# A change to a kernel

A Trainium2 kernel in raw Bass. Each change is traced through the code before it is run; then its result is given, and at the end why.

## The inputs

From the reference program:

~~~python
D_MODEL = 1024
BATCH = 1
SEQ = 512
DEPTH = 1
HGRN_KDIM = 128
HGRN_VDIM = 128
HGRN_HEADS = D_MODEL // HGRN_KDIM
HGRN_WIDTH = HGRN_HEADS * HGRN_KDIM
GLA_CHUNK = 64
SG_CHUNK = 128
SG_GROUP_CH = 128
SG_GROUPS = D_MODEL // SG_GROUP_CH
SG_WIDTH = SG_GROUPS * SG_GROUP_CH
IN_SPLITS = (HGRN_WIDTH, HGRN_WIDTH, HGRN_WIDTH, HGRN_WIDTH, HGRN_WIDTH,
             SG_WIDTH, SG_WIDTH, SG_WIDTH, D_MODEL, D_MODEL)
IN_WIDTH = 5 * HGRN_WIDTH + 3 * SG_WIDTH + 2 * D_MODEL
RMS_EPS = 1e-6
LN_EPS = 1e-5
LB_FLOOR = 1e-20
CHUNK = 64
MIX_WIDTH = D_MODEL
POOL_WIDTH = MIX_WIDTH // 2
POOL_WINDOWS = (2, 4, 8, 16)
POOL_GROUP = POOL_WIDTH // len(POOL_WINDOWS)
ATTN_HEADS = 8
HEAD_DIM = (MIX_WIDTH - POOL_WIDTH) // ATTN_HEADS
ATTN_WIDTH = ATTN_HEADS * HEAD_DIM
IDX_HEADS = 8
IDX_DIM = 64
TOPK_MAX = 256
Q_BLOCK = 128
ROPE_THETA = 10000.0
MEM_TOKENS = 256
MEM_HEADS = 4
MEM_HEAD_DIM = 128
MEM_WIDTH = MEM_HEADS * MEM_HEAD_DIM
N_GROUPS = 4
EXPERTS_PER_GROUP = 8
def setup_inputs(seed=0):
    out = dict(first_inputs(seed))
    for name, value in second_inputs(seed + 1).items():
        if name != "x":
            out[name + "_2"] = value
    return out
def setup_inputs(seed=0):
    import zlib
    import numpy as np
    out = dict(_drawn_inputs(seed))
    spreads = {}
    factors = {'ln_b': 3.783,
     'q_norm_2': 5.612,
     'k_norm_2': 4.76,
     'idx_k_norm_2': 3.475,
     'xattn_norm_2': 5.247,
     'mem_norm_2': 4.311,
     'xattn_q_norm_2': 5.267,
     'xattn_k_norm_2': 7.776,
     'router_group_b_2': 19.16,
     'router_expert_b_2': 35.247,
     'ffn_norm_2': 8.0}
    for name, (base, spread) in spreads.items():
        noise = np.random.default_rng([zlib.crc32(name.encode()), seed]).standard_normal(out[name].shape)
        drawn = base * np.exp(spread * noise) if base else spread * noise
        out[name] = __import__('jax').numpy.asarray(drawn.astype(out[name].dtype))
    for name, factor in factors.items():
        out[name] = (out[name] * factor).astype(out[name].dtype)
    return out
~~~

## The kernel

This version passes the check below. Parts that the changes do not touch are left out, as marked.

~~~python
from contextlib import ExitStack
import numpy as np
import concourse.bass as bass
from concourse import mybir
ALU = mybir.AluOpType
ACT = mybir.ActivationFunctionType
AX_X = mybir.AxisListType.X
F32 = mybir.dt.float32
I32 = mybir.dt.int32
P = 128
T = 512
D = 1024
KT = D // P
NB = T // P
# ... lines 15 to 23 left out
MEM = 256
FF = 256
EXPERTS = 32
EPG = 8
CAP = 64
PAIRS = EXPERTS // 2
SLOT_ROUNDS = T // CAP
# ... lines 31 to 65 left out
def slot_value(unit):
    kind, n = unit
    if kind == "p":
        return 16 * (n // QKV + 1)
    if kind == "v":
        return 16 * (n // 4 + 1)
    slot, before = UG_SLOT[unit]
# ... lines 73 to 78 stand in the diff
    def __call__(self, ins):
        ins.then_inc(self.sem, 1)
        self.n += 1
# ... lines 82 to 86 left out
def flat(ap):
    return ap.rearrange("p a c -> p (a c)")
class Core:
    def __init__(self, nc, ctx, dram):
        self.nc, self.ctx, self.dram = nc, ctx, dram
        self.names = 0
        self.scope, self.held = ExitStack(), []
# ... lines 94 to 101 stand in the diff
        self.held.append(handle)
        return handle
    def recycle(self):
        runs = []
        for n in sorted(h.num for h in self.held):
            if runs and runs[-1][1] == n:
                runs[-1][1] = n + 1
            else:
                runs.append([n, n + 1])
        with self.nc.Block() as block:
            @block.gpsimd
            def _(pool):
                for a, b in runs:
                    pool.sem_clear(range(a, b))
        self.scope.close()
        self.scope, self.held = ExitStack(), []
    def slot(self, j):
        return self.W[:, j, :].rearrange("p (k c) -> p k c", c=P)
    def first_tiles(self, name, slots, kt=KT):
        def issue(sp, free):
            for i, j in enumerate(slots):
                free(j)
                sp.dma_start(self.W[:, j, 0:kt * P], self.dram[name][i]).then_inc(self.w_in[j], 16)
        return issue
    def first_group(self, name, n):
        def issue(sp, free):
            for j in range(n):
                free(j)
                sp.dma_start(self.W[:, j, :], self.dram[name][0:1, :, j, :].rearrange("h p c -> p (h c)"))\
                    .then_inc(self.w_in[j], 16)
        return issue
    def whole(self, name, base, n, c):
        def issue(sp, free):
            free(base + n - 1)
# ... lines 136 to 172 stand in the diff
    nc, dram = core.nc, core.dram
    core.ones = ctx.enter_context(nc.sbuf_tensor("ones", [P, P], F32))
    core.ident = ctx.enter_context(nc.sbuf_tensor("ident", [P, P], F32))
    core.cols = ctx.enter_context(nc.sbuf_tensor("cols", [P, NCOLS], F32))
    core.eps = ctx.enter_context(nc.sbuf_tensor("eps", [P, 3], F32))
    core.spare = ctx.enter_context(nc.sbuf_tensor("spare", [P, 4], F32))
    core.xT = ctx.enter_context(nc.sbuf_tensor("xT", [P, KT, T], F32))
    core.hT = ctx.enter_context(nc.sbuf_tensor("hT", [P, KT, T], F32))
    loaded = core.sem("constants_loaded")
    with nc.Block() as block:
        @block.sync
        def _(sp):
            sp.dma_start(core.xT[:], dram["xT"][:]).then_inc(loaded, 16)
# ... lines 186 to 195 left out
def col(core, name, k=0):
    c = COLS[name] + k
    return core.cols[:, c:c + 1]
def rms_norm(core, src, dst, kt, n, weight, ahead=()):
    nc = core.nc
    sq_ready, sum_ready, rs_ready = core.sem("sq_ready"), core.sem("sum_ready"), core.sem("rs_ready")
    with (nc.sbuf_tensor(f"sq{core.names}", [P, kt, n], F32) as sq,
          nc.sbuf_tensor(f"rs{core.names}", [P, n], F32) as rs,
          nc.psum_tensor(f"sum{core.names}", [P, 512], F32) as total, nc.Block() as block):
# ... lines 205 to 209 left out
        def _(act):
            nc.scalar.preload_act_table_set(LN_EXP)
            for k in range(kt):
                nc.scalar.activation(sq[:, k], src[:, k], ACT.Square).then_inc(sq_ready, 1)
# ... lines 214 to 217 left out
            nc.scalar.activation(rs[:], rs[:], ACT.Exp, scale=-0.5).then_inc(rs_ready, 1)
# ... lines 219 to 230 left out
def gla_stage(core, yaT, vg, uT, gT):
    nc, dram, hT = core.nc, core.dram, core.hT
    F_, B_, Q_, G_, V_ = range(QKV)
    scale = float(P) ** -0.5
    with ExitStack() as ctx:
        def sb(name, shape, dt=F32):
            return ctx.enter_context(nc.sbuf_tensor("gla_" + name, shape, dt))
        def ps(name, shape):
            return ctx.enter_context(nc.psum_tensor("gla_" + name, shape, F32))
# ... lines 240 to 254 left out
        S = sb("states", [P, 6, P])
        ed = sb("edge_decay", [P, 2, NB])
        sq = sb("sq", [P, T])
        rs = sq
# ... lines 259 to 269 left out
        proj_done, evac = core.sem("proj_done"), core.sem("evacuated")
# ... lines 271 to 279 left out
        w0 = list(core.w_n)
        with nc.Block() as block:
# ... lines 282 to 535 left out
            def operands(dve, i, chain, previous, exponents_next, sums_next):
# ... lines 537 to 551 left out
                def level_log(l):
                    half = P >> (l + 1)
# ... lines 554 to 562 left out
                def level_scale(l):
                    half = P >> (l + 1)
# ... lines 565 to 675 left out
def blend_stage(core, yaT, vg, uT, gT, mT, xr, ahead=()):
    nc, dram, hT = core.nc, core.dram, core.hT
    with ExitStack() as ctx:
        def sb(name, shape):
            return ctx.enter_context(nc.sbuf_tensor("bl_" + name, shape, F32))
# ... lines 681 to 692 left out
        w0 = list(core.w_n)
        TILES = 4 * KT
        FIRST_MIX = 6
        with nc.Block() as block:
# ... lines 697 to 709 left out
            def merge_tile(pe, m):
# ... lines 711 to 717 left out
                src = hT if m % 2 == 0 else yaT if m < 2 * KT else uT
# ... lines 719 to 803 left out
def residual_stage(core, name, kt, src, x_from=None):
    nc, dram = core.nc, core.dram
    w = dram[name]
    J = 4
    with nc.psum_tensor(name + "_p", [P, J, 512], F32) as pp, nc.Block() as block:
        done, added = [core.sem("proj") for _ in range(J)], core.sem("added")
        w0 = list(core.w_n)
# ... lines 811 to 836 left out
def residual_norm_stage(core, name, src, weight, x_from=None, first=None, rs1=None, scale=None, mem=None, before=(),
                        ahead=()):
    nc, dram, xT = core.nc, core.dram, core.xT
    w = dram[name]
    J = 4
    with ExitStack() as ctx:
        def sb(n, shape):
            return ctx.enter_context(nc.sbuf_tensor(f"rn_{n}{core.names}", shape, F32))
        def ps(n, shape):
            return ctx.enter_context(nc.psum_tensor(f"rn_p_{n}{core.names}", shape, F32))
        sq, acc, accw, rs = sb("sq", [P, 2, T]), sb("acc", [P, T]), sb("acc_w", [P, T]), sb("rs", [P, T])
# ... lines 848 to 856 left out
        w0 = list(core.w_n)
# ... lines 858 to 966 left out
def mid_stage(core, bias, v2, y2, y2T, qkT, u, ahead=()):
    nc, dram, hT = core.nc, core.dram, core.hT
# ... lines 969 to 971 left out
    with ExitStack() as ctx:
        def sb(n, shape):
            return ctx.enter_context(nc.sbuf_tensor("mid_" + n, shape, F32))
        def ps(n, shape):
            return ctx.enter_context(nc.psum_tensor("mid_p_" + n, shape, F32))
# ... lines 977 to 980 left out
        zk, sq, rs, tmp = sb("zk", [P, T]), sb("sq", [P, 2, T]), sb("rs", [P, 4, T]), sb("tmp", [P, T])
        rel, acc, best = sb("rel", [P, 3, T]), [sb(f"acc_{b}", [P, (b + 1) * P]) for b in (1, 2, 3)], sb("best", [P, 3, 8])
        pw, pp, pss, pr = ps("proj", [P, 2, 512]), ps("score", [P, 3, 512]), ps("sum", [P, 512]), ps("rot", [P, 2, 512])
        aux, proj_done, proj_out, sq_done, ss_done, rs_done, zn_done, dup_done, rot_done, rot_used, out_done = (
# ... lines 985 to 988 left out
        w0 = list(core.w_n)
# ... lines 990 to 993 left out
        filled = [16, 16, 16, 16, 32, *[16] * 8, *[48] * NB, 32, 32]
# ... lines 995 to 1206 left out
    for j, n in enumerate((48, 16, 16, 16, 32, 32, *[16] * 6)):
        core.w_n[j] += n
def cross_stage(core, qT, kT, v, oT, ahead=()):
    nc, hT = core.nc, core.hT
    H, MB = 4, MEM // P
    scale = float(P) ** -0.5
    with ExitStack() as ctx:
        def sb(n, shape):
# ... lines 1215 to 1221 stand in the diff
        q_done, sq_done, ss_done, rs_done, zn_done, s_done, nm_done, p_done, n_done, t_done, t_out, o_done, y_out, dch, ach = (
            core.sem("cr_" + n) for n in ("q", "squares", "sums", "rs", "q_normed", "scores", "negmax", "probs", "normed",
                                          "turned", "turned_out", "o_done", "y_out", "dve_chain", "act_chain"))
        w0 = list(core.w_n)
        with nc.Block() as block:
# ... lines 1227 to 1231 left out
            def _(pe):
                def project(h, half):
                    if half == 0:
                        pe.wait_ge(core.w_in[h], w0[h] + 16)
# ... lines 1236 to 1242 left out
                def sums(h):
# ... lines 1244 to 1246 left out
                    nc.tensor.matmul(pss[:], core.ones[:], sq[:, h % 2], start=True, stop=True).then_inc(ss_done, 1)
# ... lines 1248 to 1254 left out
                def turn(h):
                    pe.wait_ge(n_done, h + 1)
                    for c in range(MB):
                        if h:
                            pe.wait_ge(t_out, MB * (h - 1) + c + 1)
                        for b in range(NB):
                            last = nc.tensor.transpose(pT[:, c, b * P:(b + 1) * P], pr[:, h % 2, b, c * P:(c + 1) * P],
                                                       core.ident[:])
                        last.then_inc(t_done, 1)
# ... lines 1264 to 1296 left out
            def _(act):
                chain = Chain(act, ach)
                def query(h):
# ... lines 1300 to 1303 left out
                    nc.scalar.activation(sq[:, h % 2], pq[:, h % 2, :], ACT.Square).then_inc(sq_done, 1)
                def inverse(h):
# ... lines 1306 to 1309 left out
                    nc.scalar.activation(rs[:, h % 2], rs[:, h % 2], ACT.Exp, scale=-0.5).then_inc(rs_done, 1)
# ... lines 1311 to 1379 left out
def sparse_attention_stage(core, qkT, v, bias, yT, first, u, y2, memT, kmT, vm, ahead=()):
    nc, dram, hT = core.nc, core.dram, core.hT
# ... lines 1382 to 1385 left out
    with ExitStack() as ctx:
        def sb(n, shape):
            return ctx.enter_context(nc.sbuf_tensor("sa_" + n, shape, F32))
# ... lines 1389 to 1396 left out
        sq, rs = y2[:, 0:2], y2[:, 2:4]
# ... lines 1398 to 1406 left out
        w0 = list(core.w_n)
        wv = core.wide(4, 4, T)
        with nc.Block() as block:
# ... lines 1410 to 1418 left out
            def _(pe):
# ... lines 1420 to 1429 left out
                def turn(i):
                    t, b = units[i]
                    pe.wait_ge(n_done, i + 1)
                    for hh in range(2):
                        x = 2 * i + hh
                        if x >= RINGT:
                            pe.wait_ge(t_out, x - RINGT + 1)
                        for c in range(b + 1):
                            last = nc.tensor.transpose(pT[:, x % RINGT, c * P:(c + 1) * P],
                                                       pr[:, i % RINGP, hh, c * P:(c + 1) * P], core.ident[:])
                        last.then_inc(t_done, 1)
# ... lines 1441 to 1671 left out
def moe_front_stage(core, omT, x_rows, gate, most, ix, ixg, hg, hg_in):
    nc, dram, xT = core.nc, core.dram, core.xT
    G = EXPERTS // EPG
    XK = 4
    UNITS_N = SLOT_ROUNDS * EXPERTS
    h_rows = core.hT[:].rearrange("p k t -> p (k t)").rearrange("p (n d) -> p n d", d=D)
    with ExitStack() as ctx:
        def sb(n, shape, dt=F32):
            return ctx.enter_context(nc.sbuf_tensor("mf_" + n, shape, dt))
        def ps(n, shape):
# ... lines 1682 to 1695 stand in the diff
        pC = pt[:, 256:256 + EXPERTS]
        ptl = pt[:, 0:NB * 36].rearrange("p (n c) -> p n c", c=36)
        pRn = pR[:, 0:NB * EXPERTS].rearrange("p (n e) -> p n e", e=EXPERTS)
        aux, wr_in, wr_ready, proj_done, added = (core.sem(n) for n in ("aux", "router_loaded", "router_scaled", "xo_done", "x_added"))
        turned, rows_out, sq_out, ss_ready, rs_ready = (core.sem(n) for n in (
            "x_turned", "x_rows_out", "squares", "squares_summed", "rs"))
# ... lines 1702 to 1706 left out
        w0 = list(core.w_n)
        with nc.Block() as block:
            @block.sync
            def _(sp):
                sp.dma_start(wr[:], dram["w_router"].rearrange("p (k c) -> p k c", c=36)).then_inc(wr_in, 16)
                for j in range(4, KT):
                    sp.dma_start(core.W[:, j, 0:XK * P], dram["w_xo"][j]).then_inc(core.w_in[j], 16)
                sp.dma_start(br[:], dram["router_b"][0:1].partition_broadcast(P)).then_inc(aux, 16)
                sp.dma_start(desc[:], dram["moe_table"][:, 0:32]).then_inc(aux, 16)
# ... lines 1716 to 1732 stand in the diff
                    pe.wait_ge(core.w_in[i], w0[i] + 16)
                    if i >= 2:
                        pe.wait_ge(added, i - 1)
                    for k in range(XK):
                        last = nc.tensor.matmul(pp[:, i % 2, :], core.slot(i)[:, k, :], omT[:, k, :], start=(k == 0),
                                                stop=(k == XK - 1))
                    last.then_inc(proj_done, 1)
                def follow(i):
# ... lines 1741 to 1743 left out
                    for n in range(NB):
                        last = nc.tensor.transpose(pX[:, i % 2, n * P:(n + 1) * P], xT[:, i, n * P:(n + 1) * P],
# ... lines 1746 to 1782 left out
            def _(act):
# ... lines 1784 to 1803 left out
                nc.scalar.activation(rs[:], s1[:], ACT.Ln, bias=core.eps[:, 0:1], scale=1.0 / D).then_inc(rs_ready, 1)
                act.wait_ge(rs_ready, 1)
                nc.scalar.activation(rs[:], rs[:], ACT.Exp, scale=-0.5).then_inc(rs_ready, 1)
                act.wait_ge(rs_ready, 2)
                for n in range(NB):
                    nc.scalar.activation(h_rows[:, n], x_rows[:, n], ACT.Copy, scale=rs[:, n:n + 1]).then_inc(h_scaled, 1)
# ... lines 1810 to 1824 left out
            def _(dve):
# ... lines 1826 to 1843 left out
                for i in range(KT):
                    dve.wait_ge(proj_done, i + 1)
                    nc.vector.tensor_tensor(xT[:, i], xT[:, i], pp[:, i % 2, :], ALU.add).then_inc(added, 1)
# ... lines 1847 to 1849 left out
                nc.vector.tensor_reduce(s1[:], ss[:], AX_X, ALU.add).then_inc(ss_ready, 1)
# ... lines 1851 to 1896 left out
                nc.vector.tensor_scalar(ixg[:, 0:PAIRS], ix[:, 0:PAIRS], 1, None, ALU.arith_shift_right).then_inc(ix_ready, 1)
# ... lines 1898 to 1915 left out
def experts_stage(core, most, ix, ixg, hg, hg_in):
    nc, dram = core.nc, core.dram
    with ExitStack() as ctx:
        def sb(n, shape, dt=F32):
            return ctx.enter_context(nc.sbuf_tensor("ex_" + n, shape, dt))
        ixc = sb("ix", [P, 7], I32)
        hgT = sb("rowsT", [P, KT, P])
        sa, hid, hidT = sb("silu", [P, 2, FF]), sb("hidden", [P, 2, FF]), sb("hiddenT", [P, 2, FF])
        ys = sb("y", [P, 2, D])
        preset = sb("preset", [P, 16])
        pG = ctx.enter_context(nc.psum_tensor("ex_p_gu", [P, 2, 512], F32))
        pT = ctx.enter_context(nc.psum_tensor("ex_p_T", [P, 2, 512], F32))
        pH = ctx.enter_context(nc.psum_tensor("ex_p_H", [P, 512], F32))
        pY = ctx.enter_context(nc.psum_tensor("ex_p_Y", [P, 2, 512], F32))
        y_out, y_free = [core.sem("y_stored"), core.sem("y_stored")], core.sem("y_free")
# ... lines 1931 to 1965 stand in the diff
                        run(r)
            @block.gpsimd
            def _(pool):
                def column(src, u):
                    return src[:, u:u + 1] if isinstance(u, int) else src[:, bass.ds(u, 1)]
                def gather(u, e):
                    pool.wait_ge(t_done, u + 1)
                    chain(nc.gpsimd.tensor_copy(ixc[:, e:e + 1], column(ixg, u)))
                    nc.gpsimd.indirect_dma_start(
                        out=hg[:, e, :], out_offset=None, in_=core.h_rows[:],
                        in_offset=bass.IndirectOffsetOnAxis(ap=ixc[:, e:e + 1], axis=0),
                        bounds_check=T - 1, oob_is_err=False).then_inc(hg_in[e], 16)
                def scatter(u, e):
                    own = ixc[:, 2 + e:3 + e]
                    chain(nc.gpsimd.tensor_copy(own, column(ix, u)))
                    pool.wait_ge(ya, u + 2)
                    nc.gpsimd.tensor_tensor(ixc[:, 4:5], own, own, ALU.add)
                    pool.wait_ge(yb, u + 2)
                    nc.gpsimd.tensor_tensor(ixc[:, 5:6], own, own, ALU.add)
                    nc.gpsimd.indirect_dma_start(
                        out=core.Y[:], out_offset=bass.IndirectOffsetOnAxis(ap=ixc[:, 2 + e:3 + e], axis=0),
                        in_=ys[:, e, :], in_offset=None, bounds_check=2 * T - 1, oob_is_err=False).then_inc(y_out[e], 16)
                def y_is_out(e, value):
                    pool.wait_ge(y_out[e], value)
                    nc.gpsimd.tensor_tensor(ixc[:, 6:7], ixc[:, 2 + e:3 + e], ixc[:, 2 + e:3 + e], ALU.add).then_inc(y_free, 1)
                def run(r):
# ... lines 1992 to 1994 left out
                    scatter(first, 0)
# ... lines 1996 to 1998 left out
                    with pool.Fori(0, n // 2 - 1) as i:
                        u = pool.snap(i * 2 + (first + 1))
                        out = pool.snap(i * 16 + 16 * (h + 1))
                        gather(u + 3, 0)
                        scatter(u, 1)
                        y_is_out(0, out)
                        gather(u + 4, 1)
                        scatter(u + 1, 0)
# ... lines 2007 to 2014 stand in the diff
                gather(1, 1)
                gather(2, 0)
                chain.restart()
                run(0)
                pool.wait_ge(y_out[1], 16 * (PAIRS // 2))
                for e in range(2):
                    pool.wait_ge(hg_in[e], 16 * (PAIRS // 2 + 2 - e))
                with pool.If(pool.value_load(most[0:1, 0:1], min_val=0, max_val=T) > CAP):
                    with pool.Fori(1, SLOT_ROUNDS) as r:
                        run(r)
                    pool.wait_ge(y_out[1], 16 * (SLOT_ROUNDS * PAIRS // 2))
                    for e in range(2):
                        pool.wait_ge(hg_in[e], 16 * (SLOT_ROUNDS * PAIRS // 2 + 2 - e))
            @block.tensor
            def _(pe):
                def turn(u, e, seq):
                    pe.wait_ge(hg_in[e], seq)
                    pe.wait_ge(ta_out, u + 1)
                    pe.wait_ge(tb_out, u + 1)
                    for k in range(KT):
# ... lines 2035 to 2050 stand in the diff
                    pe.wait_ge(hid_done, u + 3)
                    pe.wait_ge(hT_done, u + 1)
                    for f in range(FF // P):
# ... lines 2054 to 2061 stand in the diff
                    for half in range(2):
                        for f in range(FF // P):
# ... lines 2064 to 2107 stand in the diff
                    with pe.Fori(1, SLOT_ROUNDS) as r:
                        run(r)
            @block.scalar
            def _(act):
                def silu(u, e):
                    act.wait_ge(gu_done, u + 1)
                    act.wait_ge(hid_done, u + 1)
                    nc.scalar.activation(sa[:, e], pG[:, e, 0:FF], ACT.Silu).then_inc(silu_done, 1)
                def copy_y(u, e):
                    act.wait_ge(d_done, u + 1)
                    act.wait_ge(y_free, u + 1)
# ... lines 2119 to 2137 left out
            def _(dve):
                chain = Chain(dve, dch)
                def copy_rows(u):
                    dve.wait_ge(t_done, u + 3)
                    if not (isinstance(u, int) and u == 0):
                        dve.wait_ge(gu_done, u)
                    for a, out in enumerate((ta_out, tb_out)):
                        ffn = core.cols[:, COLS["ffn"] + 4 * a:COLS["ffn"] + 4 * a + 4]
                        nc.vector.tensor_tensor(hgT[:, 4 * a:4 * a + 4, :], pT[:, a, :].rearrange("p (k c) -> p k c", c=P),
                                                ffn.unsqueeze(2).to_broadcast([P, 4, P]), ALU.mult).then_inc(out, 1)
                def hidden(u, e):
# ... lines 2149 to 2151 left out
                    nc.vector.tensor_tensor(hid[:, e], sa[:, e], pG[:, e, FF:2 * FF], ALU.mult).then_inc(hid_done, 1)
                def copy_hidden(u, e):
                    dve.wait_ge(th_done, u + 1)
                    nc.vector.tensor_copy(hidT[:, e], pH[:, 0:FF]).then_inc(hT_done, 1)
                def copy_y(u, e):
                    dve.wait_ge(d_done, u + 1)
                    dve.wait_ge(y_free, u + 1)
                    nc.vector.tensor_copy(ys[:, e, 512:1024], pY[:, 1, :]).then_inc(yb, 1)
                def run(r):
                    first, n = r * PAIRS, PAIRS
                    hidden(first, 0)
                    copy_rows(first + 1)
                    copy_hidden(first, 0)
                    with dve.Fori(0, n // 2 - 1) as i:
                        u = dve.snap(i * 2 + (first + 1))
                        hidden(u, 1)
                        copy_rows(u + 1)
                        copy_y(u - 1, 0)
                        copy_hidden(u, 1)
                        hidden(u + 1, 0)
                        copy_rows(u + 2)
                        copy_y(u, 1)
# ... lines 2174 to 2183 stand in the diff
                copy_rows(0)
                run(0)
                with dve.If(dve.value_load(most[0:1, 0:1], min_val=0, max_val=T) > CAP):
                    with dve.Fori(1, SLOT_ROUNDS) as r:
                        run(r)
def combine_stage(core, x_rows, gate, out):
    nc = core.nc
    rows = core.Y.rearrange("(n p c) d -> n p c d", p=P, c=2)
    g = core.W2[:, 0:2 * NB, :].rearrange("p (n c) d -> p n c d", c=2)
    with nc.Block() as block:
# ... lines 2194 to 2196 left out
        def _(sp):
            for n in range(NB):
                sp.dma_start(g[:, n], rows[n]).then_inc(got[n], 16)
# ... lines 2200 to 2212 left out
def build(nc, dram, out):
    with ExitStack() as ctx:
        core = Core(nc, ctx, dram)
        load_constants(core, ctx)
        rs1 = ctx.enter_context(nc.sbuf_tensor("rs_final", [P, T], F32))
        core.W3 = ctx.enter_context(nc.sbuf_tensor("weight_slots_3", [P, 4, KT * P], F32))
        room3 = core.W3[:].rearrange("p s c -> p (s c)")
        yaT = room3.rearrange("p (k t) -> p k t", t=T)
        kmT = room3[:, 0:4 * MEM].rearrange("p (h m) -> p h m", m=MEM)
        vm = room3[:, 4 * MEM:4 * MEM + 2 * T].rearrange("p (m d) -> p m d", d=T)
        memT = room3[:, 4 * T:8 * T].rearrange("p (k m) -> p k m", m=MEM)
        omT = room3[:, 4 * T:8 * T].rearrange("p (h t) -> p h t", t=T)
        with ExitStack() as first:
            vg = first.enter_context(nc.sbuf_tensor("v_rows", [P, NB, D], F32))
            gT = core.W[:, 0:4, :].rearrange("p s c -> p (s c)").rearrange("p (g t) -> p g t", t=T)
            def opening(sp, free):
                sp.dma_start(core.wide(5, 4, 512), dram["w_v"][0]).then_inc(core.w_in[5], 16)
                for n in range(3):
                    sp.dma_start(core.W[:, 9 + n, :], dram["w_u"][n]).then_inc(core.w_in[9 + n], 16)
# ... lines 2232 to 2242 left out
        with ExitStack() as mix:
            def sb(name, shape):
                return mix.enter_context(nc.sbuf_tensor(name, shape, F32))
# ... lines 2246 to 2251 left out
            mid_stage(core, bias, v2, y2, y2T, qkT, pool_u, [
                core.first_tiles("w_pool_in", range(4, 8)), core.first_tiles("w_xk", range(8, 12))])
            core.recycle()
            sparse_attention_stage(core, qkT, v2, bias, y2T, 4, pool_u, y2, memT, kmT, vm, [
                core.first_tiles("w_out2", range(4))])
            core.recycle()
            residual_norm_stage(core, "w_out2", y2T, "xattn", rs1=rs1[:], scale="final",
                                ahead=[core.first_tiles("w_xq", range(4))])
        with ExitStack() as moe:
            def sb(name, shape, dt=F32):
                return moe.enter_context(nc.sbuf_tensor(name, shape, dt))
# ... lines 2263 to 2278 stand in the diff
def _tiles(w):
    k, c = w.shape
    return np.ascontiguousarray(w.reshape(k // P, P, c // P, P).transpose(2, 1, 0, 3)).reshape(c // P, P, k)
def _rows(w):
    return np.ascontiguousarray(w.reshape(w.shape[0] // P, P, w.shape[1]).transpose(1, 0, 2))
def layout(inputs):
    a = {k: np.asarray(v) for k, v in inputs.items()}
    arr = {"xT": _rows(np.ascontiguousarray(a["x"][0].T))}
# ... lines 2287 to 2310 left out
    gw, uw, dw = (a[f"expert_w_{n}_2"][0] for n in ("gate", "up", "down"))
    gu = np.concatenate([gw.reshape(EXPERTS, KT, P, FF), uw.reshape(EXPERTS, KT, P, FF)], 3)
# ... lines 2313 to 2315 left out
    arr["w_xo"] = _tiles(a["xattn_wo_2"][0])
# ... lines 2317 to 2327 left out
def shape_constants():
# ... lines 2329 to 2332 left out
    for l in range(LEVELS):
        half = P >> (l + 1)
        masks[:, l] = ((s[:, None] // (2 * half)) == (s[None] // (2 * half))) & ((s[:, None] // half) != (s[None] // half))
    masks[:, LEVELS] = np.eye(P)
    half = 32
# ... lines 2338 to 2362 left out
def kernel(**inputs):
# ... lines 2364 to 2367 left out
    dram = {k[3:]: nc.dram_tensor(k, v.shape, mybir.dt.from_np(v.dtype), kind="ExternalInput").ap()
# ... lines 2369 to 2373 left out
~~~

## The check

Each version is built for the chip and then run in the instruction-level simulator with its race detector on. The run must end, and the outputs must be finite and agree with the reference within bounds. A version can fail by a data race, a semaphore race, a deadlock, NaN or inf, wrong values, a read of memory that it has not written, or a refusal by the build. The simulator fills memory that was never written with NaN and refuses most reads of bytes that still belong to an earlier tile.

## Change 1, to the kernel above

~~~diff
--- before.py
+++ after.py
@@ -73,6 +73,12 @@
     if slot == 5:
         return 16 * (3 if before[0] == "v" else 4)
     return 16 if before is None or before[0] == "v" else 16 + slot_value(before)
+PLACES = 10
+PARTS = [("g", 0, 0), ("g", 0, 1)]
+for _u in range(1, PAIRS):
+    PARTS += [("g", _u, 0), ("g", _u, 1), ("d", _u - 1, 0)]
+PARTS.append(("d", PAIRS - 1, 0))
+PART_AT = {part: n for n, part in enumerate(PARTS)}
 class Chain:
     def __init__(self, eng, sem):
         self.eng, self.sem, self.n = eng, sem, 0
@@ -94,8 +100,7 @@
         self.W = ctx.enter_context(nc.sbuf_tensor("weight_slots", [P, SLOTS, KT * P], F32))
         self.w_in = [ctx.enter_context(nc.semaphore(f"weight_slot_{j}")) for j in range(SLOTS)]
         self.w_n = [0] * SLOTS
-        self.gu_in = [[ctx.enter_context(nc.semaphore(f"gate_up_in_{e}{h}")) for h in range(2)] for e in range(3)]
-        self.dn_in = [ctx.enter_context(nc.semaphore(f"down_in_{e}")) for e in range(3)]
+        self.place_in = [ctx.enter_context(nc.semaphore(f"place_in_{i}")) for i in range(PLACES)]
     def sem(self, name):
         self.names += 1
         handle = self.scope.enter_context(self.nc.semaphore(f"{name}_{self.names}"))
@@ -136,37 +141,32 @@
             sp.dma_start(self.wide(base, n, c), self.dram[name].rearrange("p (k c) -> p k c", c=c))\
                 .then_inc(self.w_in[base], 16)
         return issue
-    def place_gu(self, e, h):
-        if e == 2:
-            return (self.xT, self.hT)[h][:].rearrange("p k t -> p (k t)").rearrange("p (s c) -> p s c", c=KT * P)
-        return (self.W2, self.W)[e][:, 4 * h:4 * h + 4, :]
-    def place_dn(self, e):
-        return self.W3[:] if e == 2 else (self.W2, self.W)[e][:, 8:12, :]
-    def pair_gu(self, e, h):
-        return self.place_gu(e, h).rearrange("p s c -> p (s c)").rearrange("p (x k c) -> p x k c", x=2, c=2 * FF)
-    def pair_dn(self, e):
-        return self.place_dn(e).rearrange("p s c -> p (s c)").rearrange("p (x f c) -> p x f c", x=2, c=D)
-    def load_pair_gu_half(self, sp, e, h, gu_src):
-        sp.dma_start(self.place_gu(e, h), gu_src[h]).then_inc(self.gu_in[e][h], 16)
-    def load_pair_gu(self, sp, e, gu_src):
-        for h in range(2):
-            self.load_pair_gu_half(sp, e, h, gu_src)
-    def load_pair_dn(self, sp, e, dn_src):
-        sp.dma_start(self.place_dn(e), dn_src).then_inc(self.dn_in[e], 16)
-    def pair_weights(self, x):
-        def flat_src(ap):
-            return ap.rearrange("x p c -> p (x c)").rearrange("p (s c) -> p s c", c=KT * P)
-        return [flat_src(self.dram["w_gu"][bass.ds(x, 1), :, h, :]) for h in range(2)], \
-            flat_src(self.dram["w_dn"][bass.ds(x, 1)])
-    def first_pair(self, sp, free):
-        gu_src, dn_src = self.pair_weights(0)
-        self.load_pair_gu(sp, 0, gu_src)
-        self.load_pair_dn(sp, 0, dn_src)
-    def first_pairs(self, sp, free):
-        for e in range(2):
-            gu_src, dn_src = self.pair_weights(e)
-            self.load_pair_gu(sp, e, gu_src)
-            self.load_pair_dn(sp, e, dn_src)
+    def place(self, i):
+        def quarters(t):
+            return t[:].rearrange("p k t -> p (k t)").rearrange("p (s c) -> p s c", c=KT * P)
+        if i < 6:
+            j = (0, 4, 8, 8, 0, 4)[i]
+            return (self.W2 if i < 3 else self.W)[:, j:j + 4, :]
+        return (self.W3[:], quarters(self.xT), quarters(self.hT), self.W4[:])[i - 6]
+    def as_gate_up(self, i):
+        return self.place(i).rearrange("p s c -> p (s c)").rearrange("p (x k c) -> p x k c", x=2, c=2 * FF)
+    def as_down(self, i):
+        return self.place(i).rearrange("p s c -> p (s c)").rearrange("p (x f c) -> p x f c", x=2, c=D)
+    def load_gate_up(self, sp, i, pair, h):
+        src = self.dram["w_gu"][bass.ds(pair, 1), :, h, :].rearrange("x p c -> p (x c)").rearrange("p (s c) -> p s c", c=KT * P)
+        sp.dma_start(self.place(i), src).then_inc(self.place_in[i], 16)
+    def load_down(self, sp, i, pair):
+        src = self.dram["w_dn"][bass.ds(pair, 1)].rearrange("x p c -> p (x c)").rearrange("p (s c) -> p s c", c=KT * P)
+        sp.dma_start(self.place(i), src).then_inc(self.place_in[i], 16)
+    def load_part(self, sp, c):
+        kind, u, h = PARTS[c]
+        if kind == "g":
+            self.load_gate_up(sp, c % PLACES, u, h)
+        else:
+            self.load_down(sp, c % PLACES, u)
+    def first_parts(self, sp, free):
+        for c in range(4):
+            self.load_part(sp, c)
     def wide(self, j, n, c):
         return self.W[:, j:j + n, :].rearrange("p s c -> p (s c)").rearrange("p (k c) -> p k c", c=c)
 def load_constants(core, ctx):
@@ -1215,7 +1215,7 @@
             return ctx.enter_context(nc.sbuf_tensor("cr_" + n, shape, F32))
         def ps(n, shape):
             return ctx.enter_context(nc.psum_tensor("cr_p_" + n, shape, F32))
-        sq, rs = sb("sq", [P, 2, T]), sb("rs", [P, 2, T])
+        sq, rs = (core.W4[:, n, :].rearrange("p (i t) -> p i t", t=T) for n in range(2))
         pr, prT = sb("probs", [P, 2, NB, MEM]), sb("probsT", [P, 2, MB, T])
         mx, nm, sm, rc = (sb(n, [P, H, NB]) for n in ("max", "negmax", "sum", "rec"))
         pq, pss, pS, pT, pO = ps("q", [P, 2, 512]), ps("sum", [P, 512]), ps("S", [P, NB, MEM]), ps("T", [P, MB, 512]), ps("O", [P, 512])
@@ -1682,14 +1682,15 @@
             return ctx.enter_context(nc.psum_tensor("mf_p_" + n, shape, F32))
         wr, br, desc, ids = sb("router", [P, KT, 36]), sb("bias", [P, 36]), sb("desc", [P, 32]), sb("ids", [P, 2 * NB])
         before, iota = sb("before", [P, P]), sb("iota", [P, UNITS_N])
-        sq, ss, s1, rs = sb("sq", [P, NB, 512]), sb("ss", [P, NB, 3]), sb("ss_all", [P, NB]), sb("rs", [P, NB])
+        sq = flat(core.W4[:, 0:2, :]).rearrange("p (n c) -> p n c", c=512)
+        ss, s1, rs = sb("ss", [P, NB, 3]), sb("ss_all", [P, NB]), sb("rs", [P, NB])
         zT, logits = sb("zT", [36, T]), sb("logits", [P, NB, 36])
         gx, gk, go = sb("gx", [P, NB, G]), sb("gk", [P, NB, G]), sb("go", [P, NB, G])
         em, ek, A = (sb(n, [P, NB, EXPERTS]) for n in ("em", "ek", "A"))
         Ac, O, OR = sb("A_before", [P, NB + 1, EXPERTS]), sb("chosen", [P, 2, NB, EXPERTS]), sb("ranks", [P, 2, NB, EXPERTS])
         m = sb("m", [P, 8, NB])
         at, rank, rnd, slot, unit = (sb(n, [P, 2 * NB]) for n in ("at", "rank", "round", "slot", "unit"))
-        at_slot, at_unit = sb("at_slot", [P, 2 * NB, CAP]), flat(sq).rearrange("p (j e) -> p j e", e=UNITS_N)
+        at_slot, at_unit = sb("at_slot", [P, 2 * NB, CAP]), flat(core.W4[:, 0:2, :]).rearrange("p (j e) -> p j e", e=UNITS_N)
         unit_id, slot_id = sb("unit_id", [P, 2 * NB, EXPERTS]), sb("slot_id", [P, 2 * NB, CAP])
         pp, pX, pz = ps("out", [P, 2, 512]), ps("rows", [P, 2, 512]), ps("router", [P, 512])
         pt, pR, pL = ps("logits", [P, 512]), ps("before", [P, 512]), ps("list", [P, 512])
@@ -1716,17 +1717,15 @@
                 sp.dma_start(ids[:], dram["moe_table"][:, 64:64 + 2 * NB]).then_inc(aux, 16)
                 sp.dma_start(before[:], dram["before"][:]).then_inc(aux, 16)
                 sp.dma_start(iota[:], dram["moe_iota"][:]).then_inc(aux, 16)
-                gu_src, dn_src = core.pair_weights(1)
-                gu_src2, dn_src2 = core.pair_weights(2)
-                core.load_pair_dn(sp, 1, dn_src)
-                for h in range(2):
-                    sp.wait_ge(proj_done, 4 * (h + 1))
-                    core.load_pair_gu_half(sp, 1, h, gu_src)
-                core.load_pair_dn(sp, 2, dn_src2)
+                sp.wait_ge(proj_done, 4)
+                core.load_part(sp, 4)
+                sp.wait_ge(proj_done, KT)
+                core.load_part(sp, 5)
+                core.load_part(sp, 6)
                 sp.wait_ge(z_done, 1)
-                core.load_pair_gu_half(sp, 2, 0, gu_src2)
+                core.load_part(sp, 7)
                 sp.wait_ge(h_stored, 16 * NB)
-                core.load_pair_gu_half(sp, 2, 1, gu_src2)
+                core.load_part(sp, 8)
             @block.tensor
             def _(pe):
                 def project(i):
@@ -1931,35 +1930,37 @@
         ix_ready, t_done, ta_out, tb_out, gu_done, silu_done, hid_done, th_done, hT_done, d_done, ya, yb = (
             core.sem(n) for n in ("ix_ready", "rows_turned", "turned_a", "turned_b", "gate_up", "silu", "hidden",
                                   "hidden_turned", "hiddenT", "down", "y_a", "y_b"))
-        gw, dw = core.gu_in, core.dn_in
-        gu = [[core.pair_gu(e, h) for h in range(2)] for e in range(3)]
-        dn = [core.pair_dn(e) for e in range(3)]
-        fills = [len(range(e, PAIRS, 3)) for e in range(3)]
+        place_in = core.place_in
+        fills = [len(range(i, len(PARTS), PLACES)) for i in range(PLACES)]
+        gu_at, dn_at = ((0, 1), (2, 3)), (4, 5)
         dch, ach = core.sem("dve_chain"), core.sem("act_chain")
         with nc.Block() as block:
             @block.sync
             def _(sp):
                 def first_round():
-                    for u in range(PAIRS):
-                        if u + 3 < PAIRS:
-                            gu_src, dn_src = core.pair_weights(u + 3)
-                            sp.wait_ge(gu_done, u + 1)
-                            core.load_pair_gu(sp, u % 3, gu_src)
-                            sp.wait_ge(d_done, u + 1)
-                            core.load_pair_dn(sp, u % 3, dn_src)
+                    core.load_part(sp, PLACES - 1)
+                    for c in range(PLACES, len(PARTS)):
+                        kind, u, h = PARTS[c - PLACES]
+                        sp.wait_ge(gu_done if kind == "g" else d_done, u + 1)
+                        core.load_part(sp, c)
+                def load_pair(e, pair):
+                    for h in range(2):
+                        core.load_gate_up(sp, gu_at[e][h], pair, h)
+                    return pair
                 def run(r):
                     first, n = r * PAIRS, PAIRS
                     sp.wait_ge(gu_done, first)
                     sp.wait_ge(d_done, first)
-                    core.first_pairs(sp, None)
+                    for e in range(2):
+                        load_pair(e, e)
+                        core.load_down(sp, dn_at[e], e)
                     with sp.Fori(0, n // 2 - 1) as i:
                         for e in range(2):
-                            gu_src, dn_src = core.pair_weights(i * 2 + (2 + e))
                             done = sp.snap(i * 2 + (first + e + 1))
                             sp.wait_ge(gu_done, done)
-                            core.load_pair_gu(sp, e, gu_src)
+                            pair = load_pair(e, sp.snap(i * 2 + (2 + e)))
                             sp.wait_ge(d_done, done)
-                            core.load_pair_dn(sp, e, dn_src)
+                            core.load_down(sp, dn_at[e], pair)
                 first_round()
                 with sp.If(sp.value_load(most[0:1, 0:1], min_val=0, max_val=T) > CAP):
                     with sp.Fori(1, SLOT_ROUNDS) as r:
@@ -2007,8 +2008,8 @@
                         y_is_out(1, out)
                         chain.restart()
                     u = first + n - 1
+                    scatter(u, 1)
                     gather(u + 3, 0)
-                    scatter(u, 1)
                     y_is_out(0, (h + n // 2) * 16)
                     chain.restart()
                 chain = Chain(pool, ix_ready)
@@ -2035,16 +2036,16 @@
                         last = nc.tensor.transpose(pT[:, k // 4, (k % 4) * P:(k % 4 + 1) * P],
                                                    hg[:, e, k * P:(k + 1) * P], core.ident[:])
                     last.then_inc(t_done, 1)
-                def gate_up(u, e, b, w):
+                def gate_up(u, e, at, w):
                     pe.wait_ge(ta_out, u + 2)
                     pe.wait_ge(tb_out, u + 2)
                     pe.wait_ge(hid_done, u + 1)
                     for k in range(KT):
                         if k % 4 == 0:
-                            pe.wait_ge(gw[b][k // 4], w)
+                            pe.wait_ge(place_in[at[k // 4]], w[k // 4])
                         for x in range(2):
                             rows = slice(CAP * x, CAP * x + CAP)
-                            last = nc.tensor.matmul(pG[rows, e, :], hgT[:, k, rows], gu[b][k // 4][:, x, k % 4, :],
+                            last = nc.tensor.matmul(pG[rows, e, :], hgT[:, k, rows], core.as_gate_up(at[k // 4])[:, x, k % 4, :],
                                                     start=(k == 0), stop=(k == KT - 1))
                     last.then_inc(gu_done, 1)
                 def turn_hidden(u, e):
@@ -2054,8 +2055,8 @@
                         last = nc.tensor.transpose(pH[:, f * P:(f + 1) * P], hid[:, e, f * P:(f + 1) * P],
                                                    core.ident[:])
                     last.then_inc(th_done, 1)
-                def down(u, e, b, w):
-                    pe.wait_ge(dw[b], w)
+                def down(u, e, at, w):
+                    pe.wait_ge(place_in[at], w)
                     pe.wait_ge(hT_done, u + 2)
                     pe.wait_ge(ya, u + 1)
                     pe.wait_ge(yb, u + 1)
@@ -2064,44 +2065,56 @@
                             for x in range(2):
                                 rows = slice(CAP * x, CAP * x + CAP)
                                 last = nc.tensor.matmul(pY[rows, half, :], hidT[:, e, f * P + CAP * x:f * P + CAP * x + CAP],
-                                                        dn[b][:, x, f, half * 512:half * 512 + 512], start=(f == 0),
+                                                        core.as_down(at)[:, x, f, half * 512:half * 512 + 512], start=(f == 0),
                                                         stop=(f == FF // P - 1))
                     last.then_inc(d_done, 1)
+                def filled_first(c):
+                    return 16 * (c // PLACES + 1)
+                def gate_up_first(u):
+                    at = [PART_AT["g", u, h] for h in range(2)]
+                    gate_up(u, u % 2, [c % PLACES for c in at], [filled_first(c) for c in at])
+                def down_first(u):
+                    c = PART_AT["d", u, 0]
+                    down(u, u % 2, c % PLACES, filled_first(c))
                 def first_round():
                     for u in range(PAIRS):
-                        gate_up(u, u % 2, u % 3, 16 * (u // 3 + 1))
-                        turn(u + 1, (u + 1) % 2, 16 * ((u + 1) // 2 + 1))
+                        gate_up_first(u)
+                        if u + 1 < PAIRS:
+                            turn(u + 1, (u + 1) % 2, 16 * ((u + 1) // 2 + 1))
                         if u:
-                            down(u - 1, (u - 1) % 2, (u - 1) % 3, 16 * ((u - 1) // 3 + 1))
+                            down_first(u - 1)
                         turn_hidden(u, u % 2)
-                    u = PAIRS - 1
-                    down(u, u % 2, u % 3, 16 * (u // 3 + 1))
+                    down_first(PAIRS - 1)
+                    turn(PAIRS, 0, 16 * (PAIRS // 2 + 1))
                 def run(r):
                     first, n = r * PAIRS, PAIRS
                     h = r * (PAIRS // 2)
-                    def filled(b, i):
-                        return i * 16 + (r * (16 * (PAIRS // 2)) + 16 * (fills[b] - PAIRS // 2 + 1))
-                    gate_up(first, 0, 0, filled(0, 0))
+                    def filled(at, i):
+                        return i * 16 + (r * (16 * (PAIRS // 2)) + 16 * (fills[at] - PAIRS // 2 + 1))
+                    def gate_up_at(u, e, i):
+                        gate_up(u, e, gu_at[e], [pe.snap(filled(at, i)) for at in gu_at[e]])
+                    def down_at(u, e, i):
+                        down(u, e, dn_at[e], pe.snap(filled(dn_at[e], i)))
+                    gate_up_at(first, 0, 0)
                     turn(first + 1, 1, 16 * (h + 1))
                     turn_hidden(first, 0)
                     with pe.Fori(0, n // 2 - 1) as i:
                         u = pe.snap(i * 2 + (first + 1))
                         w = pe.snap(i * 16 + 16 * (h + 1))
-                        w0, w1 = pe.snap(filled(0, i)), pe.snap(filled(1, i))
-                        gate_up(u, 1, 1, w1)
+                        gate_up_at(u, 1, i)
                         turn(u + 1, 0, w + 16)
-                        down(u - 1, 0, 0, w0)
+                        down_at(u - 1, 0, i)
                         turn_hidden(u, 1)
-                        gate_up(u + 1, 0, 0, w0 + 16)
+                        gate_up_at(u + 1, 0, i + 1)
                         turn(u + 2, 1, w + 16)
-                        down(u, 1, 1, w1)
+                        down_at(u, 1, i)
                         turn_hidden(u + 1, 0)
                     u, w = first + n - 1, 16 * (h + n // 2)
-                    gate_up(u, 1, 1, filled(1, n // 2 - 1))
+                    gate_up_at(u, 1, n // 2 - 1)
+                    down_at(u - 1, 0, n // 2 - 1)
+                    turn_hidden(u, 1)
+                    down_at(u, 1, n // 2 - 1)
                     turn(u + 1, 0, w + 16)
-                    down(u - 1, 0, 0, filled(0, n // 2 - 1))
-                    turn_hidden(u, 1)
-                    down(u, 1, 1, filled(1, n // 2 - 1))
                 turn(0, 0, 16)
                 first_round()
                 with pe.If(pe.value_load(most[0:1, 0:1], min_val=0, max_val=T) > CAP):
@@ -2174,10 +2187,10 @@
                         copy_hidden(u + 1, 0)
                     u = first + n - 1
                     hidden(u, 1)
-                    copy_rows(u + 1)
                     copy_y(u - 1, 0)
                     copy_hidden(u, 1)
                     copy_y(u, 1)
+                    copy_rows(u + 1)
                 for j, (s, n) in enumerate(((ta_out, 1), (tb_out, 1), (t_done, 2), (hid_done, 2), (hT_done, 1), (ya, 1),
                                             (yb, 1), (y_free, 2))):
                     nc.vector.memset(preset[:, j:j + 1], 0.0).then_inc(s, n)
@@ -2263,16 +2276,16 @@
             core.h_rows = nc.dram_tensor("h_rows", [T, D], F32).ap()
             core.Y = nc.dram_tensor("expert_rows", [2 * T, D], F32).ap()
             core.W2 = sb("weight_slots_2", [P, SLOTS, KT * P])
+            core.W4 = sb("weight_slots_4", [P, 4, KT * P])
             x_rows, hg = sb("x_rows", [P, NB, D]), sb("ex_rows", [P, 2, D])
             gate = sb("gate", [P, NB, 2])
             most, ix, ixg = sb("most", [P, 1], I32), sb("ix_all", [P, P], I32), sb("ix_rows", [P, P + 3], I32)
             hg_in = [moe.enter_context(nc.semaphore(f"rows_in_{e}")) for e in range(2)]
             qmT = x_rows[:].rearrange("p n (a c) -> p (n a) c", c=T)[:, 0:4]
-            cross_stage(core, qmT, kmT, vm, omT, [core.first_pair, core.first_tiles("w_xo", range(4), 4)])
+            cross_stage(core, qmT, kmT, vm, omT, [core.first_parts, core.first_tiles("w_xo", range(4), 4)])
             core.recycle()
             moe_front_stage(core, omT, x_rows, gate, most, ix, ixg, hg, hg_in)
             experts_stage(core, most, ix, ixg, hg, hg_in)
-            core.recycle()
             combine_stage(core, x_rows, gate, out)
 def _vec(a):
     return np.asarray(a).reshape(-1, P).T
~~~

### Trace

1. Hunks in order.
 - `PLACES`, `PARTS`, `PART_AT`: 48 parts over ten places.
 - `place_in`: 10 semaphores replace 6 + 3.
 - `place`, `as_gate_up`, `as_down`, `load_*`, `first_parts` replace the pair helpers.
 - cross: `sq`, `rs` move into `W4[:, 0]`, `W4[:, 1]`.
 - moe front: `sq`, `at_unit` move into `W4[:, 0:2]`; SP loads parts 4 to 8.
 - experts SP: part ring in round 0, fixed places later.
 - experts Pool: tail `scatter` goes before `gather`.
 - experts PE: semaphore indices and counts; the round's last `turn` moves to the end.
 - experts DVE: tail `copy_rows` moves to the end.
 - build: `W4` allocated, `first_parts` used, the last `recycle` removed.

2. Parts. The list runs g0a g0b g1a g1b d0 g2a g2b d1 g3a g3b d2 and so on: 2 + 15·3 + 1 = 48. PE consumes gate_up(u) and then down(u-1), which is the list order. `c % 10` gives places 0 to 7 five fills and places 8 and 9 four, as `fills` computes.

3. Shapes. A place is 4·1024 = 4096 floats. `as_gate_up` is 2·4·512 = 4096 and `as_down` is 2·2·1024 = 4096. `quarters(xT)` is 8·512 = 4096. `W4[:, n, :]` is 1024 = 2·512; `W4[:, 0:2]` is 2048 = 4·512 = 8·256. All agree.

4. Could an early fill overwrite live data? `first_parts` writes W2 0:12 and W 8:12 during cross. Cross reads `w_in[h]` for four heads, from `w_xq` in slots 0 to 3; `w_xo` then goes into the same four. `w_xk` in 8 to 11 belonged to an earlier stage. W2 is new in this scope. Part 4 (W 0:4) follows `sp.wait_ge(proj_done, 4)`, so tiles 0 to 3 are consumed. Parts 5 (W 4:8) and 6 (W3, with `omT`) follow `proj_done` at 8, the last reader of both. Part 7 (xT) waits `z_done` and part 8 (hT) waits `h_stored` at 16·NB; the removed code gave the same two tensors these guards. Part 9 (W4) is issued inside the next Block, after `at_unit` has finished with it. Each early place is guarded.

5. Round 0 refills. `for c in range(PLACES, len(PARTS))` waits on part c-10. c = 10 (d2, place 0) waits gu_done 1; c = 14 (g4b, place 4) waits d_done 1, since PARTS[4] is d0; c = 47 (d15, place 7) has PARTS[37], so u comes from the part ten earlier. Could SP wait on something PE cannot reach? Part c-10 always precedes c in PE order, and every part before c has already been issued. No cycle. PE waits `16 * (c // PLACES + 1)`: c = 47 gives 80, the fifth fill. The earlier fill of a place has been consumed before the next is issued, so no two in-flight DMAs share a semaphore. The Trainium skill says an intermediate DMA count does not show which bytes landed, and here only full multiples of 16 are awaited.

6. Later rounds use places 0 to 5, each with five earlier fills. `filled(at, 0)` at r = 1 is 128 + 16·(5-8+1) = 96, the sixth fill; i = 7 gives 208, the thirteenth; r = 2 starts at 224, the fourteenth. Eight fills a round match: two entry fills shared between e's plus seven loop trips gives 1 + 7 per place. SP enters after gu_done and d_done reach `first`, so round 0 has released all places. In the loop, d_done for pair e needs gate_up of the following pair, whose weights were loaded earlier. It closes.

7. Round tail, u = 15, presets applied. PE: gate_up(15), down(14), turn_hidden(15), down(15), turn(16).
 - gate_up(15) needs ta_out 17 = 1 + copy_rows(0..15); copy_rows(15) is in the DVE loop's last trip.
 - down(14) needs hT_done 16 (copy_hidden(14), in the loop) and ya 15 (copy_y(13)).
 - DVE hidden(15), copy_y(14): d_done 15, y_free 15 against 2 + 14 = 16 from Pool's loop. copy_hidden(15) follows.
 - down(15) needs hT_done 17 and ya 16 (copy_y(14)). copy_y(15) needs d_done 16 and y_free 16: met.
 - turn(16) needs hg_in[0] at 144, the ninth gather there, gather(16), issued in Pool's last trip, and ta_out 17: met.
 - copy_rows(16) needs t_done 19 = 2 + 17 turns and gu_done 16: met.

8. Pool tail: scatter(15) waits ya and yb 17, from copy_y(15), which needs nothing further from Pool. gather(18) waits t_done 19, from turn(16), which also guards the overwrite of `hg[:, 0]`. y_is_out(0, 128) is the eighth even store. The swap exchanges `ixc` columns 3 and 0, which are disjoint. The final hg_in waits, 160 and 144, match ten even and nine odd gathers. ACT's lines here are left out, but its visible waits in `copy_y` are the same counts.

9. Removed `recycle`. Does combine need its clear? `combine_stage` takes its own semaphores. Old ones stay held, which costs numbers only: 12 slots, 10 places and the stage names printed are below the 256 on the core, of which some are reserved. Block boundaries already separate moe front from experts with no recycle, so reuse of W2 by `g` is ordered by the same boundary; all W2 loads were awaited by PE. Y stores are awaited on both `y_out` (y_is_out for 0, 128 for 1).

10. Space in experts, bytes per partition. With SLOTS 12 (its line is left out, indices reach 11): W and W2 98304; W3, W4, xT, hT, x_rows 81920; hg 8192; rs_final 2048; ones and ident 1024; eps and spare 28; gate, most, ix, ixg 1072. Sum 192588. Stage: ixc 28, rowsT 4096, silu, hidden and hiddenT 6144, y 8192, preset 64 = 18524. Total 211112, plus cols. The Trainium skill puts about 208 KiB as usable, leaving about 1,700 bytes, about 420 columns at most. NCOLS is left out; weights of eight columns each would need dozens to exceed it. Moe front's printed tensors come to about 15.5 KB, cross about 16.6 KB, both lower. Tight, but nothing printed overflows.

11. Operands: the shapes of the matmul operands and the partition slices are unchanged; extra `pe.snap` values use registers in the later rounds, a modest growth. `gw`, `dw`, `gu`, `dn` have no remaining printed reader.

12. No printed line yields a fault. The riskiest new accesses are part 6 into W3 over `omT`, closed by `sp.wait_ge(proj_done, KT)`, and W4's 16 KiB, which fits by the sum. A pass is forecast, with the space margin the remaining doubt.

Verdict before the run: it passes the check (chance of passing: 84 in 100).

### Result

The version failed with a data race.

~~~text
RaceCondition: Single-core race (core 0)
WRITE(ex_ix) without proper synchronization with prior op READ(ex_ix) which is Pool instruction #114, but this WRITE is only synchronized with Pool instructions through #110.
Prior Instruction I-7349 :  PL TensorTensor wait:S[y_stored_158]>=R[Pool_tmp_7317] out=[dt.int32@ex_ix_set+6:[[7, 128], [1, 1]]] in=[dt.int32@ex_ix_set+3:[[7, 128], [1, 1]], dt.int32@ex_ix_set+3:[[7, 128], [1, 1]]] op=AluOpType.add  update:S[y_free_159]++1
Current Instruction I-7354 :  PL TensorCopy out=[dt.int32@ex_ix_set+3:[[7, 128], [1, 1]]] in=[dt.int32@ix_all_set+15:[[128, 128], [1, 1]]]  update:S[ix_ready_160]++1
~~~

## Trying a fix

The WRITE, I-7354, is the TensorCopy into `ex_ix` column 3 from `ix_all` column 15: the first instruction of the tail's `scatter(u, 1)`, u = 15. The READ, I-7349, Pool #114, is `y_is_out(1, out)` in the last trip: it waits on `y_stored_158`, reads column 3 and raises `y_free_159`. The last chained copy before it, in `scatter(u + 1, 0)`, is likely #110, followed by two adds, the DMA and #114. Queue order is not credited. Formerly the chained copy of `gather(u + 3, 0)` stood between; the swapped tail lines removed it. The repair must order #114 before the copy. `copy_y(15)` waits `y_free` 16, which needs that `y_is_out`, so a `ya` wait of 17 ahead of the copy supplies this. Placed inside `scatter`, it keeps the new order and also covers column 2 at a round's first `scatter`.

~~~diff
--- before.py
+++ after.py
@@ -1979,6 +1979,6 @@
                 def scatter(u, e):
                     own = ixc[:, 2 + e:3 + e]
+                    pool.wait_ge(ya, u + 2)
                     chain(nc.gpsimd.tensor_copy(own, column(ix, u)))
-                    pool.wait_ge(ya, u + 2)
                     nc.gpsimd.tensor_tensor(ixc[:, 4:5], own, own, ALU.add)
                     pool.wait_ge(yb, u + 2)
~~~

The `ya` wait passes only after `copy_y(15)`, which itself waited `y_free` 16, so the column copy now follows the read at #114. No count or byte changes, and Pool reaches the same wait without any operation another engine needs in between. The doubt is whether the detector carries the order through `y_free` and ACT, whose tail is left out, and whether this race hid another in the moved turn or the ring. Chance of passing: 82 in 100.

The patched version passed the check.

The pass confirms that the `ya` wait before the index copy closes the reported race; the patched version was not run on a chip. It cures that race with more order than needed: each `scatter` now waits before its copy, the loop's included. That ACT's `copy_y` raises `ya` after its `y_free` wait is taken from lines left out; the pass agrees with it. The claim that the patch "also covers column 2 at a round's first `scatter`" rests on left-out lines and was not tested alone.

## Why change 1 failed

By the message, the check does not count issue order on Pool as ordering a write after a read. Before the change the wait on the gather's chained copy, likely inside the partly left-out `Chain`, covered the read. The Trainium skill (TensorE: Matmul & The Clock Gate) calls each Q7 core strict FIFO, and these operands all start at partition 0, so each core touches its own partitions: a fault for the checker only.

The trace in hindsight. Step 8 stopped short at "The swap exchanges `ixc` columns 3 and 0, which are disjoint." That holds for the two copies, but it compared the two swapped calls with each other, not the moved call with its new neighbour, the `y_is_out(1, out)` that ends the printed loop. Step 8 also offered "scatter(15) waits ya and yb 17" without noting that the copy precedes both; moving the `ya` wait ahead of the copy is what the patched version does.

Step 5 has a slip: part 14 is g5a, not g4b, since parts 11 and 12 are g4a and g4b and part 13 is d3. It is harmless, since the wait depends on PARTS[4] = d0, as stated. Step 12 is false in turn: "No printed line yields a fault" overlooks these lines, and the riskiest accesses it lists are not the ones that failed. The deciding counts in steps 7 and 8 hold. The trace named no fault at all and forecast a pass.

To carry over. When Pool calls are reordered under this race detector, list each scratch column that a moved call reads or writes, and the earlier Pool accesses that conflict with it: reads and writes before a write, writes before a read. Then name the semaphore wait or explicit drain that covers each, since a call moved away may have carried it.
